# A change to a kernel

A Trainium2 kernel in raw Bass. Each change is traced through the code before it is run; then its result is given, and at the end why.

## The inputs

From the reference program:

~~~python
D_MODEL = 1024
BATCH = 1
SEQ = 512
DEPTH = 2
N_A = DEPTH // 2
N_B = DEPTH - N_A
POOL_WINDOWS = (2, 4, 8, 16)
POOL_GROUP = D_MODEL // len(POOL_WINDOWS)
N_HEADS = 16
HEAD_DIM = 64
N_KV_GROUPS = 4
HEADS_PER_GROUP = N_HEADS // N_KV_GROUPS
CMP_STRIDE = 16
CMP_LEN = 2 * CMP_STRIDE
CMP_HIDDEN = 128
SLC_BLOCK = 64
N_SELECT = 16
WINDOW = 512
Q_BLOCK = 64
N_BRANCH = 3
ROPE_THETA = 500000.0
ROT_DIM = HEAD_DIM // 4
D_FF = 2816
CONV_W = 3
PLE_DIM = 256
EPS = 1e-6
NEG = -1e30
FORCE_SCORE = 1e4
N_Q_HEADS = 8
N_KV_HEADS = 2
GROUP = N_Q_HEADS // N_KV_HEADS
WINDOW_2 = 128
ATTN_BLOCK = WINDOW_2
Q_WIDTH = N_Q_HEADS * HEAD_DIM
KV_WIDTH = N_KV_HEADS * HEAD_DIM
NUM_BUCKETS = 32
MAX_DISTANCE = 128
CONV_CHANNELS = D_MODEL // 2
CONV_WIDTH = 31
EVEN_IN = Q_WIDTH + 2 * KV_WIDTH + 2 * CONV_CHANNELS
EVEN_CAT = Q_WIDTH + CONV_CHANNELS
LRU_WIDTH = D_MODEL
LRU_HEADS = 8
LRU_BLOCK = LRU_WIDTH // LRU_HEADS
LRU_CONV_WIDTH = 4
RG_LRU_C = 8.0
RMS_EPS = 1e-6
LN_EPS = 1e-5
def setup_inputs(seed=0):
    out = dict(first_inputs(seed))
    for name, value in second_inputs(seed + 1).items():
        if name != "x":
            out[name + "_2"] = value
    return out
def setup_inputs(seed=0):
    import zlib
    import numpy as np
    out = dict(_drawn_inputs(seed))
    spreads = {}
    factors = {'norm_kv': 4.431,
     'cmp_pos_k': 8.0,
     'ffn_conv_b': 2.669,
     'norm_ple': 5.079,
     'norm_ffn1_2': 4.685,
     'norm_mix_2': 3.375,
     'norm_ffn2_2': 5.568,
     'attn_sinks_2': 27.675,
     'conv_ln_g_2': 22.066,
     'conv_ln_b_2': 22.727,
     'gate_a_b_2': 47.764,
     'gate_x_b_2': 31.503,
     'norm_final_2': 22.041,
     'conv_b_b_2': 8.0,
     'lru_conv_b_2': 4.387,
     'rel_bias_2': 3.17}
    for name, (base, spread) in spreads.items():
        noise = np.random.default_rng([zlib.crc32(name.encode()), seed]).standard_normal(out[name].shape)
        drawn = base * np.exp(spread * noise) if base else spread * noise
        out[name] = jnp.asarray(drawn.astype(out[name].dtype))
    for name, factor in factors.items():
        out[name] = (out[name] * factor).astype(out[name].dtype)
    return out
~~~

## The kernel

This version passes the check below. Parts that the changes do not touch are left out, as marked.

~~~python
from contextlib import ExitStack
import concourse.bass as bass
import numpy as np
from concourse import mybir
F32 = mybir.dt.float32
F32R = mybir.dt.float32r
BF16 = mybir.dt.bfloat16
I32 = mybir.dt.int32
ALU = mybir.AluOpType
ACT = mybir.ActivationFunctionType
AX = mybir.AxisListType.X
P = 128
T = 512
NT = T // P
D = 1024
ND = D // P
DFF = 2816
NF = DFF // P
HALF_F = NF // 2
SLOT = 16
# ... lines 21 to 23 left out
HD = 64
QK_SCALE = HD ** -0.5
POOL_WINDOWS = (2, 4, 8, 16)
NH = 16
NG = 4
CS = 16
NCMP = T // CS - 1
NC = 32
TAPS = 31
PAD = 3
CC = 4
# ... lines 35 to 64 left out
J0, TILES, SEGS_BEFORE = {}, [], [0]
for _name, _jobs, _tiles, _segs in STAGES:
    J0[_name] = len(TILES)
# ... lines 68 to 73 left out
PREPS = ["up0", "ple0", "kv", "up1", "ple1", "final1", "up2", "mixe", "up3", "up4", "mixo", "up5", "final2"]
GAIN = {"up0": "ffn0", "ple0": "ple0", "kv": "kv", "up1": "ffn1", "ple1": "ple1", "up2": "ffn2", "mixe": "mixe",
        "up3": "ffn3", "up4": "ffn4", "mixo": "mixo", "up5": "ffn5"}
PREP_OF = {n: i for i, n in enumerate(PREPS)}
H_COUNT = {}
_at = 0
for _name in PREPS:
    H_COUNT[_name] = _at
# ... lines 82 to 85 left out
FREE0, _at = {}, 4
for _name, _, _, _ in STAGES:
    FREE0[_name] = _at
    _at += ACC_READS[_name.rstrip("0123456789")]
STAGE_ORDER = []
# ... lines 91 to 100 left out
BAND = P + CS
# ... lines 102 to 108 left out
CS_SHIFTED, CS_DONE = NT + 1 + 2, 2 * NT + 1 + 5 + 1
T_ORDER = (0, 2, 3, 1)
# ... lines 111 to 122 stand in the diff
def use_at(x, kb):
    return sum(NT - k for k in USES[x] if k < kb) * P
# ... lines 125 to 139 left out
def build(nc, a, stop_after=None):
    with ExitStack() as ctx:
        def sb(name, shape, dt=F32, to=ctx):
            return to.enter_context(nc.sbuf_tensor(name, shape, dt))
        def sem(name):
            return ctx.enter_context(nc.semaphore(name))
# ... lines 146 to 153 left out
        h_hi = sb("h_hi", [P, ND, T], F32R)
        h_lo = sb("h_lo", [P, ND, T], F32R)
        w_raw = [sb(f"w_raw{s}", [P, SLOT * P]) for s in range(2)]
        w_hi = [sb(f"w_hi{s}", [P, SLOT * P], F32R) for s in range(2)]
        w_lo = [sb(f"w_lo{s}", [P, SLOT * P], F32R) for s in range(2)]
        vec = sb("vec", [P, NVEC])
        rs = sb("rs", [P, T])
# ... lines 161 to 164 left out
        sq = sb("sq", [P, T])
        silu_g = sb("silu_g", [P, T])
        hid = sb("hid", [P, 2, T])
        ones = sb("ones", [P, P])
        ident = sb("ident", [P, P])
# ... lines 170 to 194 left out
                cw1 = sb("cw1", [P, 2, CS, P], to=sub)
                kvc = sb("kvc", [P, 2, NG * T + 2 * CS], to=sub)
# ... lines 197 to 208 left out
            gates = sb("gates", [P, NT, 48], to=part)
            rs_col = sb("rs_col", [P, NT], to=part)
            cmask = sb("cmask", [P, NT, NC], BF16, to=part)
            cw2 = sb("cw2", [P, 3, HD], to=part)
            cpos_b = sb("cpos_b", [P, 2], to=part)
            rot = sb("rot", [P, P], to=part)
            mask_bf = sb("mask_bf", [P, 2, P], BF16, to=part)
# ... lines 216 to 229 left out
        with ExitStack() as part:
# ... lines 231 to 241 left out
            vz = sb("vz", [P, 2, NT, P], to=part)
            e_rs = sb("e_rs", [P, NT], to=part)
            glu = sb("glu", [P, CC, TAPS - 1 + T], to=part)
            cy = sb("cy", [P, CC, T], to=part)
# ... lines 246 to 250 left out
            sinks = sb("sinks", [P, 8], to=part)
            nsinks = sb("nsinks", [P, 8], to=part)
# ... lines 253 to 261 left out
        bank = [ctx.enter_context(nc.psum_tensor(f"bank{i}", [P, T], F32)) for i in range(8)]
        STAT, CONV_A, CONV_G, MISC, LN = 4, 5, 6, 7, 7
# ... lines 264 to 267 left out
        w_hi_done, w_lo_done = sem("w_hi_done"), sem("w_lo_done")
# ... lines 269 to 271 left out
        acc_free = sem("acc_free")
        x_ready = sem("x_ready")
        h_hi_done, h_lo_done = sem("h_hi_done"), sem("h_lo_done")
        sq_done, sq_added = sem("sq_done"), sem("sq_added")
# ... lines 276 to 284 left out
        pool_u_done, pool_hi_done, pool_lo_done = sem("pool_u_done"), sem("pool_hi_done"), sem("pool_lo_done")
# ... lines 286 to 292 stand in the diff
        gates_done = sem("gates_done")
# ... lines 294 to 306 left out
        kept_a, pv_done = sem("kept_a"), sem("pv_done")
# ... lines 308 to 317 stand in the diff
        lam_vec, lam_act, lgate_done, g_sig = (sem(n) for n in ("lam_vec", "lam_act", "lgate_done", "g_sig"))
# ... lines 319 to 321 left out
        gel_done, y_done, y_hi, y_lo, e_norm, glu_zero = (sem(n) for n in ("gel_done", "y_done", "y_hi", "y_lo", "e_norm", "glu_zero"))
        out_ready, stored = sem("out_ready"), sem("stored")
        fold_set, sq_sum_two = sem("fold_set"), hid[:, 1]
# ... lines 325 to 330 left out
        def col(name, m):
            at = VC[name] + m
            return vec[:, at:at + 1] if isinstance(at, int) else vec[:, bass.ds(at, 1)]
        enabled = STAGE_ORDER if stop_after is None else STAGE_ORDER[:STAGE_ORDER.index(stop_after) + 1]
# ... lines 335 to 339 left out
        def _(sp):
# ... lines 341 to 345 left out
            def load(stage, q, u):
                j = J0[stage] + u
                n = TILES[j] * P
                if j >= 1:
                    sp.wait_ge(w_lo_done, J0[stage] + q - 1)
                sp.dma_start(w_raw[j % 2][:, 0:n], a["w_" + stage][q]).then_inc(w_loaded[j % 2], 16)
            def swap_halves(r):
                sp.wait_ge(acc_free, ROPE_FREE[r])
                for base in (0, HD):
# ... lines 355 to 360 stand in the diff
                n = JOBS_OF[stage]
# ... lines 362 to 367 stand in the diff
                            sp.dma_start(pos_i[:], a["positions"].broadcast_to([P, T])).then_inc(pos_loaded, 16)
                else:
                    pairs(sp, n // 2, lambda i: [load(stage, 2 * i + u, u) for u in range(2)])
            for stage in enabled:
                if stage == "pool":
                    for half in range(2):
                        chunks = slice(half * ND // 2, (half + 1) * ND // 2)
                        sp.dma_start(x[:, chunks], a["x"][:, chunks]).then_inc(x_loaded[half], 16)
                    sp.dma_start(ident[:], a["consts"][:, 0:P]).then_inc(ident_set, 16)
                elif stage in J0:
                    load_all(stage)
                if stage in ("down0", "down1"):
# ... lines 380 to 396 stand in the diff
                    sp.dma_start(relb[:], a["rel_bias"]).then_inc(e_loaded, 16)
                    sp.dma_start(onehot[:], a["onehot"]).then_inc(e_loaded, 16)
                    sp.dma_start(outside[:], a["outside"]).then_inc(e_loaded, 16)
                    sp.dma_start(flip[:], a["consts"][:, 2 * P:3 * P]).then_inc(e_loaded, 16)
                if stage == "einv":
                    sp.wait_ge(diag_vec, 1)
                    sp.dma_start(scratch.ap().rearrange("(h d) -> h d", h=8), diag[:]).then_inc(diag_out, 16)
                    sp.wait_ge(diag_out, 16)
# ... lines 405 to 416 left out
        def _(pe):
            def three(out, wh, wl, mh, ml, first, final):
                pe.matmul(out, wh, mh, start=first, stop=False)
                pe.matmul(out, wh, ml, start=False, stop=False)
                return pe.matmul(out, wl, mh, start=False, stop=final)
            def tile_of(slot, n):
                return w_hi[slot][:, n * P:(n + 1) * P], w_lo[slot][:, n * P:(n + 1) * P]
# ... lines 424 to 451 left out
            def up(n):
                stage = f"up{n}"
                def body(i):
                    for u in range(2):
                        f, slot = 2 * i + u, (J0[stage] + u) % 2
                        pe.wait_ge(w_lo_done, J0[stage] + f + 1)
                        for g in range(2):
                            pe.wait_ge(acc_free, FREE0[stage] + 2 * f + g - 3)
                            for k in range(ND):
                                if u == 0 and g == 0:
                                    pe.wait_ge(h_lo_done, H_COUNT[stage] + k + 1)
# ... lines 463 to 466 left out
                                (stats_of_both if n == 2 else stats)(stage)
# ... lines 468 to 474 stand in the diff
                        pe.wait_ge(w_lo_done, J0[stage] + 4 * i + u + 1)
# ... lines 476 to 484 left out
            def ple(l):
                stage = f"ple{l}"
                pe.wait_ge(x_ready, x_before(stage) + ND - 1)
                def body(i):
                    for u in range(2):
# ... lines 490 to 492 left out
                        for k in range(ND):
                            if u == 0:
                                pe.wait_ge(h_lo_done, H_COUNT[stage] + k + 1)
# ... lines 496 to 499 left out
                        pe.wait_ge(acc_free, FREE0[stage] + 2 * m - 2)
                        pe.wait_ge(p_lo_done, 2 * (l + 1))
                        for k in range(2):
# ... lines 503 to 521 stand in the diff
            def rotate_compressed(width):
                pe.wait_ge(cmp_vec, 2)
                pe.wait_ge(roped, 3)
                pe.matmul(bank[5][:, 0:width], rot[:], hid[:, 0, 0:width], start=True, stop=True).then_inc(rot_done, 1)
            def turn_rs(count):
                pe.wait_ge(rs_done, count)
# ... lines 528 to 571 left out
            def attention_inputs():
# ... lines 573 to 580 left out
                for q in range(2):
                    j = J0["vproj"] + q
                    pe.wait_ge(w_lo_done, j + 1)
                    for kk in range(4):
                        k = 4 * q + kk
                        for t in range(NT):
                            if k == 0:
                                pe.wait_ge(acc_free, FREE0["vproj"] + t - 3)
                            cols = slice(t * P, (t + 1) * P)
                            w = slice(kk * T, (kk + 1) * T)
                            mm = three(bank[t][:], h2_hi[:, k, cols], h2_lo[:, k, cols], w_hi[j % 2][:, w],
                                       w_lo[j % 2][:, w], k == 0, k == ND - 1)
                            if k == ND - 1 or (k == 3 and t == NT - 1):
                                mm.then_inc(seg_done, 1)
# ... lines 595 to 604 stand in the diff
                for i in range(2):
                    for jj in range(CS):
                        blocks = kvc[:, i, 2 * jj:2 * jj + CS * NG * NC + 1:CS]
                        mm = pe.matmul(bank[STAT][:, 256 * i:256 * i + NG * NC + 1], cw1[:, i, jj], blocks,
                                       start=jj == 0, stop=jj == CS - 1)
                    mm.then_inc(cmp_mm, 1)
                pe.wait_ge(acc_free, FREE0["gates"] + 1)
# ... lines 612 to 615 left out
                def cscores(c):
                    pe.wait_ge(roped, 6 + c)
# ... lines 618 to 621 left out
                    mm.then_inc(cs_mm, 1)
                def cmasks():
# ... lines 624 to 630 stand in the diff
                          taps_in[:, 0, PAD:PAD + NG * NC], start=True, stop=True)
                for g in range(NG):
                    at = PAD + g * P
                    mm = pe.matmul(bank[MISC][:, P + g * HD:P + (g + 1) * HD], taps_in[:, 1, at:at + P], cw2[:, 2],
                                   start=True, stop=True)
                mm.then_inc(cmp_mm, 1)
                for q in range(1, 4):
                    def after(n):
# ... lines 639 to 642 left out
                        if n == 7:
                            cscores(4)
# ... lines 645 to 651 stand in the diff
                def compressed_turned():
                    for t in range(NT):
                        pe.wait_ge(cs_vec, CS_DONE + t // 2)
                        for g in range(NG):
                            mm = pe.transpose(bank[4 + t][:, g * P:(g + 1) * P], e4[:, t, g * P:(g + 1) * P], ident[:])
                        mm.then_inc(cs_turned, 1)
                def qk(u, i):
                    s, b, g = unit(u)
                    t = T_ORDER[i]
                    n, cols = (t + 1) * P, slice(t * P, (t + 1) * P)
# ... lines 662 to 739 left out
            def even():
                for q in range(6):
                    dense("ein", q, h_hi, h_lo, h_lo_done, H_COUNT["mixe"],
                          after=lambda n: stats("mixe") if n == 0 else None)
# ... lines 744 to 755 left out
                pe.wait_ge(acc_free, FREE0["einv"])
                pe.wait_ge(diag_vec, 1)
                pe.wait_ge(diag_in, 16)
                for i in range(4):
                    pe.matmul(bank[FLIP_BANKS[i]][:], flip[:], ebias[:, 2 * i:2 * i + 2].rearrange("p h s -> p (h s)"),
                              start=True, stop=True).then_inc(flipped, 1)
                part_of(bank[4][:], ND)
                def turn_values():
# ... lines 764 to 770 stand in the diff
                    lo, n = (0, P) if t == 0 else ((t - 1) * P, 2 * P)
                    cols = slice(2 * P - n, 2 * P)
                    if u == 0 and t == 0:
                        pe.wait_ge(bias_kept, 4)
                        pe.wait_ge(ident_kept, 1)
                        pe.wait_ge(k_kept, 2)
# ... lines 777 to 780 left out
                    pe.matmul(out, ident_r[:], eb_lo[:, u, cols], start=False, stop=False)
                    pe.matmul(out, eq[:, r, t * P:(t + 1) * P], kz[:, half, lo:lo + n], start=False, stop=True).then_inc(qk_done, 1)
                def turn(u, x):
                    if x == 0:
# ... lines 785 to 790 stand in the diff
                            mm = pe.transpose(bank[4 + x][:, to:to + P], eprobs[u % 3][:, t, at:at + P], ident[:])
                    mm.then_inc(turned, 1)
                def pv(u, x):
                    r, half = u // 2, u % 2
                    if half == 0 and x == 0:
# ... lines 796 to 802 stand in the diff
                        mm = pe.matmul(bank[6][:, kb * P:kb * P + n], vz[:, half, kb], eturned[u % 3][:, at:at + n],
                                       start=half == 0 and kb == 0, stop=half == 1 and kb == NT - 1, skip_group_check=True)
                    mm.then_inc(pv_done, 1)
                def taps(first, last):
                    for tap in range(first, min(last, PE_TAPS)):
                        if tap == 0:
                            pe.wait_ge(taps_made, 1)
                            pe.wait_ge(glu_zero, 1)
                            pe.wait_ge(glu_done, CC)
                        mm = pe.matmul(bank[MISC][:], tap_diag[:, tap], glu[:, CC - 1, tap:tap + T], start=tap == 0,
                                       stop=tap == PE_TAPS - 1)
                        if tap == PE_TAPS - 1:
# ... lines 815 to 821 stand in the diff
                        if i:
                            pe.wait_ge(ln_sq, c + 1)
                        mm = pe.matmul(bank[LN][:], ones[:], (cy[:, c], squares_of[c])[i], start=c == 0, stop=c == CC - 1)
# ... lines 825 to 937 left out
        def _(act):
            def split_w(j, count=None, segs=None):
                if j >= n_jobs:
                    return
                act.wait_ge(w_loaded[j % 2], 16 * (j // 2 + 1) if count is None else count)
                if j >= 2:
                    act.wait_ge(seg_done, SEGS_BEFORE[j - 1] if segs is None else segs)
                n = TILES[j] * P
                act.activation(w_hi[j % 2][:, 0:n], w_raw[j % 2][:, 0:n], ACT.Copy).then_inc(w_hi_done, 1)
# ... lines 947 to 1243 left out
            def residual(stage):
                nxt = NEXT_PREP[stage]
                for q in range(4):
                    split_w(J0[stage] + q + 1)
# ... lines 1248 to 1253 stand in the diff
                        root("mixe")
                    if c < 4:
                        act.wait_ge(acc_free, FREE0["ein"] + 2 * c + 2)
# ... lines 1257 to 1264 stand in the diff
                    act.activation(eb_hi[:, 2 * i:2 * i + 2].rearrange("p h s -> p (h s)"), bank[FLIP_BANKS[i]][:], ACT.Copy,
                                   scale=1.0 / QK_SCALE).then_inc(bias_hi, 1)
                split_w(J0["wout1"])
                act.wait_ge(zeroed, 2)
# ... lines 1269 to 1275 stand in the diff
                    act.wait_ge(nmax_done, u + 1)
                    if u >= 3:
                        act.wait_ge(turned, 2 * (u - 2))
                    for t in range(NT):
                        n = P if t == 0 else 2 * P
                        act.activation(eprobs[u % 3][:, t, 2 * P - n:], bank[t][:, 0:n], ACT.Exp, bias=st[:, 1, t:t + 1],
                                       scale=QK_SCALE, accum_out=st[:, 2, t:t + 1]).then_inc(exp_done, 1)
                    act.activation(st[:, 0], st[:, 1], ACT.Exp, bias=sinks[:, u:u + 1]).then_inc(exp_done, 1)
# ... lines 1284 to 1442 left out
        def _(dve):
            def split_w(j, count=None):
                if j >= n_jobs:
                    return
                dve.wait_ge(w_hi_done, j + 1 if count is None else count)
                n = TILES[j] * P
                dve.tensor_tensor(w_lo[j % 2][:, 0:n], w_raw[j % 2][:, 0:n], w_hi[j % 2][:, 0:n].bitcast(F32),
                                  ALU.subtract).then_inc(w_lo_done, 1)
# ... lines 1451 to 1583 left out
            def lo_of_two(m):
                hi, lo = input_of(2, m)
# ... lines 1586 to 1604 left out
            def ple(l):
                stage, nxt = f"ple{l}", NEXT_PREP[f"ple{l}"]
                j0, s0 = J0[stage], SEG0[stage]
                if l == 1:
                    dve.memset(eps_two[:], EPS * EPS).then_inc(fold_set, 1)
                    dve.memset(eps_ones[:], EPS).then_inc(fold_set, 1)
# ... lines 1611 to 1621 stand in the diff
                    u = m % 2
                    dve.wait_ge(seg_done, s0 + 2 * m + 1)
                    dve.tensor_tensor(ple_t[:, u], bank[2 * u][:], rs[:], ALU.mult).then_inc(acc_free, 1)
# ... lines 1625 to 1627 left out
                    dve.wait_ge(acc_free, FREE0[stage] + 2 * m + 2)
# ... lines 1629 to 1642 left out
                dve.scalar_tensor_tensor(out=h2_lo[:, m], in0=x[:, m], scalar=col("kv", m),
                                         in1=h2_hi[:, m].bitcast(F32), op0=ALU.mult, op1=ALU.subtract).then_inc(h2_lo_done, 1)
# ... lines 1645 to 1672 left out
            def rope_start(r, acc):
                if r >= 2:
                    dve.wait_ge(roped, r - 1)
                if r < 5:
                    dve.tensor_tensor(hid[:, r % 2], acc, rs[:], ALU.mult).then_inc(acc_free, 1)
                else:
                    dve.scalar_tensor_tensor(out=hid[:, r % 2], in0=acc, scalar=QK_SCALE, in1=rs[:], op0=ALU.mult,
                                             op1=ALU.mult).then_inc(acc_free, 1)
            def rope_end(r, out):
# ... lines 1682 to 1692 left out
                if r == 4:
                    for half in range(2):
# ... lines 1695 to 1701 stand in the diff
                for half in range(2):
                    src, to = slice(half * HD, (half + 1) * HD), slice((1 - half) * HD, (2 - half) * HD)
# ... lines 1704 to 1714 left out
            def attention_inputs():
# ... lines 1716 to 1723 left out
                for q in range(4):
                    for n in (2 * q, 2 * q + 1):
                        dve.wait_ge(seg_done, SEG0["kproj"] + n + 1)
                        if n < 4:
# ... lines 1728 to 1737 stand in the diff
                                rope_end(r - 2, kT[:, r - 2])
                            rope_start(r, bank[n % 4][:])
                        query_in_lo(n)
                    split_w(J0["kproj"] + q + 2)
# ... lines 1742 to 1747 left out
                for t in range(NT):
                    dve.wait_ge(seg_done, SEG0["vproj"] + t + 2)
                    dve.wait_ge(v_hi_done, t + 1)
                    dve.scalar_tensor_tensor(out=vst[:, t, :, :, HD:P], in0=bank[t][:].rearrange("p (b g d) -> p b g d", b=2, g=NG),
                                             scalar=rs_col[:, t:t + 1], in1=vst[:, t, :, :, 0:HD].bitcast(F32),
# ... lines 1753 to 1759 stand in the diff
                key_lows(3)
                dve.wait_ge(seg_done, SEG0["gates"] + 2)
                dve.tensor_tensor(gates[:], bank[3][:, 0:NT * 3 * NH].rearrange("p (t g) -> p t g", t=NT),
                                  rs_col[:].unsqueeze(2).broadcast_to([P, NT, 3 * NH]), ALU.mult).then_inc(acc_free, 1)
# ... lines 1764 to 1769 left out
                dve.tensor_copy(hid[:, 0, 0:NG * NC], bank[MISC][:, 0:NG * NC]).then_inc(cmp_vec, 1)
                dve.tensor_copy(vcm[:], bank[MISC][:, P:P + NG * HD].rearrange("p (g d) -> p g d", g=NG)).then_inc(cmp_vec, 1)
                for n in range(2 * 4):
                    if n % 2 == 0 and n:
                        split_w(J0["qproj"] + n // 2 + 1)
                    dve.wait_ge(seg_done, SEG0["qproj"] + n + 1)
                    if n == 1:
# ... lines 1777 to 1783 stand in the diff
                query_end(6)
# ... lines 1785 to 1788 left out
            def attention():
                dve.wait_ge(gates_done, 1)
                count = 0
                def step(ins):
# ... lines 1793 to 1881 left out
            def residual(stage):
# ... lines 1883 to 1889 left out
            def final():
# ... lines 1891 to 1895 left out
                for t in range(NT):
                    dve.tensor_scalar(hid[:, 0, t * P:(t + 1) * P], ident[:], rs[:, NT + t:NT + t + 1], None, ALU.mult)\
                        .then_inc(fold_set, 1)
                dve.wait_ge(stat_done, n + 2)
                for m in range(ND):
# ... lines 1901 to 1922 stand in the diff
                    split_w(J0["ein"] + q + 1)
                    if q == 0:
                        norm_factors("mixe")
                    for n in (2 * q, 2 * q + 1):
# ... lines 1927 to 1929 left out
                        dve.tensor_tensor(to, bank[n % 4][:], rs[:], ALU.mult).then_inc(acc_free, 1)
                    if q < 4:
                        dve.wait_ge(glu_sig, q + 1)
                        dve.tensor_tensor(glu[:, q, TAPS - 1:], hid[:, q % 2], taps_in[:, q % 2, PAD:], ALU.mult)\
                            .then_inc(glu_done, 1)
                    if q == 4:
# ... lines 1936 to 1944 stand in the diff
                    rows = slice(half * HD, (half + 1) * HD)
                    dve.tensor_tensor(kz[rows, half], bank[0][rows], rs[rows], ALU.mult).then_inc(k_kept, 1)
                dve.wait_ge(k_kept, 2)
                dve.sem_inc(acc_free, 1)
                for i in range(4):
                    dve.wait_ge(bias_hi, i + 1)
                    pair = slice(2 * i, 2 * i + 2)
# ... lines 1952 to 1958 stand in the diff
                def maxima(u, ts):
                    st = estat[:, u % 2]
                    for t in ts:
                        dve.wait_ge(qk_done, 4 * u + t + 1)
                        dve.tensor_reduce(st[:, 0, t:t + 1], bank[t][:, 0:P if t == 0 else 2 * P], AX, ALU.max, negate=True)\
# ... lines 1964 to 1970 stand in the diff
                    dve.wait_ge(exp_done, 5 * (u + 1))
                    if u >= 2:
                        dve.wait_ge(e_norm, 4 * (u - 1))
                    dve.tensor_tensor(st[:, 2], st[:, 2], st[:, 0], ALU.add).then_inc(fac_done, 1)
                    dve.wait_ge(fac_done, 2 * u + 1)
                    dve.reciprocal(st[:, 3], st[:, 2]).then_inc(fac_done, 1)
                def keep_o(r):
                    dve.wait_ge(o_hi_done, ND + r + 1)
                    dve.tensor_tensor(e_lo[:, r], bank[6][:], e_hi[:, r].bitcast(F32), ALU.subtract)\
                        .then_inc(o_lo_done, 1)
                for u in range(E_UNITS + 4):
# ... lines 1982 to 1988 stand in the diff
                        conv_taps(3, all_taps)
                    else:
# ... lines 1991 to 2001 stand in the diff
                                                     op0=ALU.mult, op1=ALU.add).then_inc(ln_vec, 1)
                    if u == LN_AT[1]:
                        dve.wait_ge(ln_act, 1)
                        dve.reciprocal(rs[:], rs[:]).then_inc(ln_vec, 1)
                        dve.wait_ge(ln_vec, CC + 1)
                        keep_o((u - 4) // 2)
                        for c in range(CC):
                            dve.tensor_tensor(cy[:, c], cy[:, c], rs[:], ALU.mult).then_inc(ln_vec, 1)
                    if u == LN_AT[1] + 1:
                        for c in range(CC):
                            dve.wait_ge(ln_hi, c + 1)
                            dve.tensor_tensor(e_lo[:, CC + c], cy[:, c], e_hi[:, CC + c].bitcast(F32), ALU.subtract)\
                                .then_inc(ln_lo, 1)
            def lam_factors():
                lam = vec[:, VC["lam"]:VC["lam"] + ND]
                count = 0
                def step(ins):
# ... lines 2019 to 2171 left out
        def _(pool):
# ... lines 2173 to 2225 left out
            def attention():
# ... lines 2227 to 2237 left out
                for r in range(4):
                    rows = slice(32 * r, 32 * (r + 1))
                    src = vcm[rows, r % 2::2].unsqueeze(2).broadcast_to([32, 2, 2, HD])
                    hi, to = (vcw[rows, r::4, at:at + HD].rearrange("p (i j) d -> p i j d", i=2) for at in (0, HD))
# ... lines 2242 to 2265 left out
            def even():
                pool.wait_ge(h_lo_done, H_COUNT["mixe"] + 1)
                pool.memset(kz[:], 0.0).then_inc(zeroed, 1)
                pool.memset(vz[:], 0.0).then_inc(zeroed, 1)
                at = VC["cb_w"] + CC - 1
# ... lines 2271 to 2276 stand in the diff
                        e = eprobs[u % 3][:, t, P if t == 0 else 0:]
                        pool.tensor_scalar(e, e, estat[:, u % 2, 3, t:t + 1], 1.0, ALU.mult, ALU.mult).then_inc(e_norm, 1)
# ... lines 2279 to 2345 left out
    half = HD // 8
    for base in (0, HD):
# ... lines 2348 to 2359 left out
        count = np.minimum(np.arange(BAND) + 1, w).astype(np.float32)
# ... lines 2361 to 2365 left out
    end = CS * np.arange(NC) + 2 * CS - 1
# ... lines 2367 to 2402 left out
    cols = lambda v: np.asarray(v).reshape(-1, P).T
# ... lines 2404 to 2428 left out
    kv = a["w_kv"]
# ... lines 2430 to 2442 left out
    glu = np.stack([ga, gb], 1).transpose(0, 2, 1, 3, 4).reshape(4, P, SLOT * P)
# ... lines 2444 to 2451 left out
    gates = np.stack([a["gate_a_w_2"][0], a["gate_x_w_2"][0]])
# ... lines 2453 to 2480 left out
~~~

## The check

Each version is built for the chip and then run in the instruction-level simulator with its race detector on. The run must end, and the outputs must be finite and agree with the reference within bounds. A version can fail by a data race, a semaphore race, a deadlock, NaN or inf, wrong values, a read of memory that it has not written, or a refusal by the build. The simulator fills memory that was never written with NaN and refuses most reads of bytes that still belong to an earlier tile.

## Change 1, to the kernel above

~~~diff
--- before.py
+++ after.py
@@ -111,12 +111,23 @@
 USES = ((0,), (1,), (2, 3))
 SLOTS = 4
 CS_BANKS = (2, 3, 4, 7)
-FLIP_BANKS = (5, 6, 7, 3)
+FLIP_BANKS = (1, 2, 7, 3)
+ACC_BANKS = {1: 5, 2: 6}
+Q_BANKS = (0, 1, 6)
 E_UNITS = 8
 E_SPANS = (4 * P, 3 * P)
 PE_TAPS = 21
-TAPS_AT, TAPS_EACH, LN_AT = 0, 5, (6, 8)
+TAPS_AT, TAPS_EACH, LN_AT = 0, 6, (5, 7)
 UNITS = 2 * NH
+FIRST_TAPS, EIN_TAPS = 8, {2: 8, 3: 8, 4: 8, 5: 7}
+TAP_STEPS = [(1, _t) for _t in range(FIRST_TAPS)]
+for _t in range(TAPS - 1 - FIRST_TAPS):
+    TAP_STEPS += [(1, FIRST_TAPS + _t), (2, _t)]
+TAP_STEPS += [(2, _t) for _t in range(TAPS - 1 - FIRST_TAPS, TAPS - 1)]
+TAP_STEPS += [(CC - 1, _t) for _t in range(PE_TAPS, TAPS)]
+TAP_PLACE = {_s: _i for _i, _s in enumerate(TAP_STEPS)}
+IN_BANK = sum(EIN_TAPS.values()) + 6
+MOVED_AT = {_c: 1 + max(_i for _i, _s in enumerate(TAP_STEPS[:IN_BANK]) if _s[0] == _c) for _c in (1, 2)}
 LAM_STEPS = 18
 def use_span(x):
     return sum(NT - kb for kb in USES[x]) * P
@@ -286,7 +297,6 @@
         aux_loaded, pos_loaded = sem("aux_loaded"), sem("pos_loaded")
         trig_step, sin_done = sem("trig_step"), sem("sin_done")
         h2_hi_done, h2_lo_done = sem("h2_hi_done"), sem("h2_lo_done")
-        kvc_done = sem("kvc_done")
         rot_in, rot_done, cos_mul, sin_mul, roped = (
             [sem("rot_in0"), sem("rot_in1")], sem("rot_done"), sem("cos_mul"), sem("sin_mul"), sem("roped"))
         rs_turned, rs_col_done = sem("rs_turned"), sem("rs_col_done")
@@ -308,10 +318,12 @@
         o_hi_done, o_lo_done = sem("o_hi_done"), sem("o_lo_done")
         e_loaded, diag_mm, diag_vec, diag_out, diag_in, flipped, bias_kept = (
             sem(n) for n in ("e_loaded", "diag_mm", "diag_vec", "diag_out", "diag_in", "flipped", "bias_kept"))
-        glu_sig, glu_done, y_seed, y_tap, y_made = (sem(n) for n in ("glu_sig", "glu_done", "y_seed", "y_tap", "y_made"))
+        glu_sig, glu_done, y_seed, y_tap, y_tap_first, y_made = (
+            sem(n) for n in ("glu_sig", "glu_done", "y_seed", "y_tap", "y_tap_first", "y_made"))
+        y_part, part_of_tap = sem("y_part"), (sq[:], silu_g[:])
         v_turned = sem("v_turned")
         bias_hi, ident_kept, taps_made, zeroed = sem("bias_hi"), sem("ident_kept"), sem("taps_made"), sem("zeroed")
-        k_kept, v_kept, sinks_neg = sem("k_kept"), sem("v_kept"), sem("sinks_neg")
+        k_kept, v_kept = sem("k_kept"), sem("v_kept")
         ln_mm, ln_vec, ln_sq, ln_act, ln_hi, ln_lo = (
             sem(n) for n in ("ln_mm", "ln_vec", "ln_sq", "ln_act", "ln_hi", "ln_lo"))
         r_seed, r_tap, rc_hi, rc_lo = (sem(n) for n in ("r_seed", "r_tap", "rc_hi", "rc_lo"))
@@ -355,6 +367,16 @@
                     low, high = slice(base, base + ROT_HALF), slice(base + ROT_HALF, base + 2 * ROT_HALF)
                     sp.dma_start(partner_of[r % 2][low], hid[high, r % 2]).then_inc(rot_in[r % 2], 16)
                     sp.dma_start(partner_of[r % 2][high], hid[low, r % 2]).then_inc(rot_in[r % 2], 16)
+            def load_attention_tables():
+                for i, n in enumerate(("cmp_w1_k", "cmp_w1_v")):
+                    sp.dma_start(cw1[:, i], a[n]).then_inc(aux_loaded, 16)
+                for i, n in enumerate(("cmp_w2_k", "cmp_w2_k", "cmp_w2_v")):
+                    sp.dma_start(cw2[:, i], a[n]).then_inc(aux_loaded, 16)
+                for i, n in enumerate(("cmp_pos_k", "cmp_pos_v")):
+                    sp.dma_start(kvc[:, i, NG * T:], a[n]).then_inc(aux_loaded, 16)
+                sp.dma_start(rot[:], a["consts"][:, P:2 * P]).then_inc(aux_loaded, 16)
+                sp.dma_start(mask_bf[:], a["mask_bf"]).then_inc(aux_loaded, 16)
+                sp.dma_start(cmask[:], a["cmask"]).then_inc(aux_loaded, 16)
             SWAPS = {("vproj", 1): (0, 1), ("gates", 0): (2, 3), ("qproj", 3): (5, 6), ("wout0", 0): (7, 8),
                      ("wout0", 1): (9, 10, 11, 12)}
             def load_all(stage):
@@ -362,6 +384,8 @@
                 if n < 8 or stage == "ple0":
                     for q in range(n):
                         load(stage, q, q)
+                        if (stage, q) == ("kproj", 1):
+                            load_attention_tables()
                         for r in SWAPS.get((stage, q), ()):
                             swap_halves(r)
                         if stage == "ple0" and q == 4 and "kproj" in enabled:
@@ -380,17 +404,6 @@
                     l = int(stage[-1])
                     sp.wait_ge(hid_done, NF * (l + 1))
                     sp.dma_start(taps_in[:, :, PAD:], a["p"][l]).then_inc(p_loaded, 16)
-                if stage == "ple0" and "kproj" in enabled:
-                    sp.wait_ge(w_lo_done, J0["ple0"] + 4)
-                    for i, n in enumerate(("cmp_w1_k", "cmp_w1_v")):
-                        sp.dma_start(cw1[:, i], a[n]).then_inc(aux_loaded, 16)
-                    for i, n in enumerate(("cmp_w2_k", "cmp_w2_k", "cmp_w2_v")):
-                        sp.dma_start(cw2[:, i], a[n]).then_inc(aux_loaded, 16)
-                    for i, n in enumerate(("cmp_pos_k", "cmp_pos_v")):
-                        sp.dma_start(kvc[:, i, NG * T:], a[n]).then_inc(aux_loaded, 16)
-                    sp.dma_start(rot[:], a["consts"][:, P:2 * P]).then_inc(aux_loaded, 16)
-                    sp.dma_start(mask_bf[:], a["mask_bf"]).then_inc(aux_loaded, 16)
-                    sp.dma_start(cmask[:], a["cmask"]).then_inc(aux_loaded, 16)
                 if stage == "ein":
                     sp.wait_ge(seg_done, SEG0["ein"])
                     sp.dma_start(sinks[:], a["sinks"].broadcast_to([P, 8])).then_inc(e_loaded, 16)
@@ -468,7 +481,7 @@
                 pairs(pe, NF // 2, body, peel=1)
             def down(n):
                 stage, nxt = f"down{n}", NEXT_PREP[f"down{n}"]
-                pe.wait_ge(acc_free, FREE0[stage])
+                pe.wait_ge(acc_free, FREE0[stage] - 2)
                 def body(i):
                     for u in range(4):
                         m, half, slot = 2 * i + u // 2, u % 2, (J0[stage] + u) % 2
@@ -503,19 +516,19 @@
                             mm = three(bank[2 * u + 1][:], *tile_of(slot, ND + k), p_hi[:, k], p_lo[:, k], k == 0, k == 1)
                         mm.then_inc(seg_done, 1)
                 pairs(pe, ND // 2, body, peel=1)
-            def dense(stage, q, hi, lo, ready, base, residual=None, after=None, chunks=ND, banks=4):
+            def dense(stage, q, hi, lo, ready, base, residual=None, after=None, chunks=ND, banks=(0, 1, 2, 3)):
                 j = J0[stage] + q
                 pe.wait_ge(w_lo_done, j + 1)
                 for g in range(2):
                     n = 2 * q + g
                     if residual is None:
-                        pe.wait_ge(acc_free, FREE0[stage] + n + 1 - banks)
+                        pe.wait_ge(acc_free, FREE0[stage] + n + 1 - len(banks))
                     elif n >= 4:
                         pe.wait_ge(x_ready, x_before(residual) + n - 3)
                     for k in range(ND):
                         if n == 0 and k < chunks:
                             pe.wait_ge(ready, base + k + 1)
-                        mm = three(bank[n % banks][:], *tile_of(j % 2, g * ND + k), hi[:, k], lo[:, k], k == 0, k == ND - 1)
+                        mm = three(bank[banks[n % len(banks)]][:], *tile_of(j % 2, g * ND + k), hi[:, k], lo[:, k], k == 0, k == ND - 1)
                     mm.then_inc(seg_done, 1)
                     if after is not None:
                         after(n)
@@ -595,10 +608,9 @@
                 j = J0["gates"]
                 pe.wait_ge(w_lo_done, j + 1)
                 pe.wait_ge(h_lo_done, H_COUNT["kv"] + ND)
-                pe.wait_ge(acc_free, FREE0["gates"] - 1)
                 for k in range(ND):
                     w = slice(k * 3 * NH, (k + 1) * 3 * NH)
-                    mm = three(bank[2][0:3 * NH, :], w_hi[j % 2][:, w], w_lo[j % 2][:, w], h_hi[:, k], h_lo[:, k],
+                    mm = three(bank[6][0:3 * NH, :], w_hi[j % 2][:, w], w_lo[j % 2][:, w], h_hi[:, k], h_lo[:, k],
                                k == 0, k == ND - 1)
                 mm.then_inc(seg_done, 1)
                 pe.wait_ge(acc_free, FREE0["kproj"] + 4)
@@ -624,7 +636,7 @@
                     for t in range(NT):
                         pe.matmul(bank[CS_BANKS[t]][:], mask_bf[:, 0], cmask[:, t].unsqueeze(1).broadcast_to([P, NH, NC]),
                                   start=False, stop=False, skip_group_check=True)
-                dense("qproj", 0, h_hi, h_lo, h_lo_done, H_COUNT["kv"], banks=2)
+                dense("qproj", 0, h_hi, h_lo, h_lo_done, H_COUNT["kv"], banks=Q_BANKS)
                 pe.wait_ge(cmp_act, 6)
                 pe.wait_ge(cmp_vec, 1)
                 pe.matmul(bank[MISC][:, 0:NG * NC], cw2[:, 0:2].rearrange("p a d -> p (a d)"),
@@ -645,7 +657,7 @@
                             cmasks()
                             for c in range(5, ND):
                                 cscores(c)
-                    dense("qproj", q, h_hi, h_lo, h_lo_done, H_COUNT["kv"], after=after, banks=2)
+                    dense("qproj", q, h_hi, h_lo, h_lo_done, H_COUNT["kv"], after=after, banks=Q_BANKS)
             def attention():
                 spare = 1 - J0["wout0"] % 2
                 p_hi_ring, p_lo_ring = w_hi[spare], w_lo[spare]
@@ -764,7 +776,7 @@
                     pe.wait_ge(acc_free, FREE0["einv"] + 2)
                     for t in range(NT):
                         cols = slice(t * P, (t + 1) * P)
-                        mm = pe.transpose(bank[6][:, cols], hid[:, 0, cols], ident[:])
+                        mm = pe.transpose(bank[4][:, cols], hid[:, 0, cols], ident[:])
                     mm.then_inc(v_turned, 1)
                 def qk(u, t):
                     r, half = u // 2, u % 2
@@ -785,6 +797,10 @@
                         pe.wait_ge(e_norm, 4 * (u + 1))
                     if u >= 1:
                         pe.wait_ge(kept_a, 2 * (u - 1) + x + 1)
+                    elif x == 0:
+                        pe.wait_ge(v_kept, 2)
+                    else:
+                        pe.wait_ge(y_tap, MOVED_AT[1])
                     for kb in (2 * x, 2 * x + 1):
                         for t in range(kb, min(kb + 2, NT)):
                             to, at = (kb % 2 * 2 + t - kb) * P, P if t == kb else 0
@@ -796,7 +812,7 @@
                         if r:
                             pe.wait_ge(o_lo_done, ND + r)
                         else:
-                            pe.wait_ge(v_kept, 2)
+                            pe.wait_ge(y_tap, MOVED_AT[2])
                     pe.wait_ge(kept_a, 2 * u + x + 1)
                     for kb in (2 * x, 2 * x + 1):
                         n, at = min(2, NT - kb) * P, x * 4 * P + kb % 2 * 2 * P
@@ -815,7 +831,8 @@
                             mm.then_inc(y_made, 1)
                 def layer_sums(i):
                     if i == 0:
-                        pe.wait_ge(y_tap, 3 * (TAPS - 1) + TAPS - PE_TAPS)
+                        pe.wait_ge(y_tap_first, TAPS - 1)
+                        pe.wait_ge(y_tap, len(TAP_STEPS))
                     else:
                         pe.wait_ge(ln_vec, CC)
                     for c in range(CC):
@@ -1248,6 +1265,15 @@
                     for g in range(2):
                         prepare(nxt, 2 * q + g)
             def even():
+                def first_products(start, end):
+                    for tap in range(start, end):
+                        if tap == 0:
+                            act.wait_ge(glu_zero, 1)
+                            act.wait_ge(sq_added, 9 * (PREP_OF["mixe"] + 1))
+                        if tap >= 2:
+                            act.wait_ge(y_tap_first, tap - 1)
+                        act.activation(part_of_tap[tap % 2], glu[:, 0, tap:tap + T], ACT.Copy, scale=col("cb_w", tap * CC))\
+                            .then_inc(y_part, 1)
                 for c in range(6):
                     split_w(J0["ein"] + c + 1)
                     if c == 0:
@@ -1257,8 +1283,11 @@
                         act.activation(taps_in[:, c % 2, PAD:], taps_in[:, c % 2, PAD:], ACT.Sigmoid).then_inc(glu_sig, 1)
                     if 1 <= c < 4:
                         act.wait_ge(glu_done, c)
-                        act.activation(cy[:, c - 1], glu[:, c - 1, TAPS - 1:], ACT.Identity, bias=col("cb_b", c - 1),
+                        to = cy[:, 0] if c == 1 else bank[ACC_BANKS[c - 1]][:]
+                        act.activation(to, glu[:, c - 1, TAPS - 1:], ACT.Identity, bias=col("cb_b", c - 1),
                                        scale=col("cb_w", (TAPS - 1) * CC + c - 1)).then_inc(y_seed, 1)
+                    if c >= 1:
+                        first_products(6 * (c - 1), 6 * c)
                 act.activation(ident_r[:], ident[:], ACT.Copy).then_inc(ident_kept, 1)
                 for i in range(4):
                     act.wait_ge(flipped, i + 1)
@@ -1269,7 +1298,7 @@
                 act.wait_ge(v_turned, 1)
                 for half in range(2):
                     cols = slice(half * HD, (half + 1) * HD)
-                    act.activation(vz[:, half, :, cols], bank[6][:].rearrange("p (t q) -> p t q", t=NT)[:, :, cols], ACT.Copy)\
+                    act.activation(vz[:, half, :, cols], bank[4][:].rearrange("p (t q) -> p t q", t=NT)[:, :, cols], ACT.Copy)\
                         .then_inc(v_kept, 1)
                 def exps(u):
                     st = estat[:, u % 2]
@@ -1611,11 +1640,11 @@
                     one, two = VC["final1"], VC["ffn2"]
                     dve.tensor_tensor(gain_two[:], vec[:, one:one + ND], vec[:, two:two + ND], ALU.mult).then_inc(fold_set, 1)
                     dve.wait_ge(fold_set, 3)
-                split_w(j0 + 1)
                 for k in range(2):
                     dve.wait_ge(p_hi_done, 2 * l + k + 1)
                     dve.tensor_tensor(p_lo[:, k], taps_in[:, k, PAD:], p_hi[:, k].bitcast(F32), ALU.subtract)\
                         .then_inc(p_lo_done, 1)
+                split_w(j0 + 1)
                 norm_factors(stage)
                 split_w(j0 + 2)
                 for m in range(ND):
@@ -1695,7 +1724,8 @@
                         rows = slice(half * HD, (half + 1) * HD)
                         ins = dve.tensor_tensor(out[rows, :, half, 0:NCMP], t[rows, half::2], c[rows, half::2, 0:NCMP],
                                                 ALU.add)
-                        ins.then_inc(roped if half else kvc_done, 1)
+                        if half:
+                            ins.then_inc(roped, 1)
                 else:
                     dve.tensor_tensor(out, t, c, ALU.add).then_inc(roped, 1)
             def key_lows(r):
@@ -1728,10 +1758,11 @@
                             for half in range(2):
                                 src = slice(half * HD, (half + 1) * HD)
                                 g = 2 * (n % 2) + half
-                                dve.tensor_tensor(kvc[0:HD, n // 2, g * T:(g + 1) * T], bank[n % 4][src], rs[src], ALU.mult).then_inc(kvc_done, 1)
+                                dve.tensor_tensor(kvc[0:HD, n // 2, g * T:(g + 1) * T], bank[n % 4][src], rs[src], ALU.mult)
                                 ins = dve.tensor_tensor(kvc[HD:P, n // 2, g * T:(g + 1) * T - 1], bank[n % 4][src, 1:T],
                                                         rs[src, 1:T], ALU.mult)
-                                ins.then_inc(acc_free if half else kvc_done, 1)
+                                if half:
+                                    ins.then_inc(acc_free, 1)
                         else:
                             r = n - 4
                             if r >= 2:
@@ -1753,7 +1784,7 @@
                                              op0=ALU.mult, op1=ALU.subtract).then_inc(acc_free, 1)
                 key_lows(0)
                 dve.wait_ge(seg_done, SEG0["gates"] + 1)
-                dve.tensor_copy(sq[0:3 * NH], bank[2][0:3 * NH]).then_inc(acc_free, 1)
+                dve.tensor_copy(sq[0:3 * NH], bank[6][0:3 * NH]).then_inc(acc_free, 1)
                 key_lows(1)
                 split_w(J0["qproj"])
                 key_lows(2)
@@ -1777,7 +1808,7 @@
                         rope_end(4, kcT)
                     if n >= 2:
                         query_end(n - 2)
-                    rope_start(n + 5, bank[n % 2][:])
+                    rope_start(n + 5, bank[Q_BANKS[n % len(Q_BANKS)]][:])
                     if 3 <= n < 7:
                         query_lo(2 * (n - 3))
                         query_lo(2 * (n - 3) + 1)
@@ -1901,22 +1932,23 @@
                     dve.scalar_tensor_tensor(out=x[:, m], in0=x[:, m], scalar=col("final2", m), in1=bank[CONV_A][:],
                                              op0=ALU.mult, op1=ALU.mult).then_inc(out_ready, 1)
             def even():
-                todo = [(0, tap) for tap in range(TAPS - 1)]
-                todo += [(c, tap) for tap in range(TAPS - 1) for c in (1, 2)] + [(CC - 1, tap) for tap in range(PE_TAPS, TAPS)]
-                place = {step: i for i, step in enumerate(todo)}
                 tapped_now = 0
-                def conv_taps(count, end=3 * (TAPS - 1)):
+                def conv_taps(count, end=2 * (TAPS - 1)):
                     nonlocal tapped_now
                     count = min(count, end - tapped_now)
-                    for c, tap in todo[tapped_now:tapped_now + count]:
-                        if (c, tap - 1) in place:
-                            dve.wait_ge(y_tap, place[c, tap - 1] + 1)
+                    for i in range(tapped_now, tapped_now + count):
+                        c, tap = TAP_STEPS[i]
+                        if (c, tap - 1) in TAP_PLACE:
+                            dve.wait_ge(y_tap, TAP_PLACE[c, tap - 1] + 1)
                         else:
                             dve.wait_ge(glu_zero, 1)
                             dve.wait_ge(glu_done, c + 1)
                             dve.wait_ge(y_seed, c + 1)
-                        dve.scalar_tensor_tensor(out=cy[:, c], in0=glu[:, c, tap:tap + T], scalar=col("cb_w", tap * CC + c),
-                                                 in1=cy[:, c], op0=ALU.mult, op1=ALU.add).then_inc(y_tap, 1)
+                        held = c in ACC_BANKS and i < MOVED_AT[c]
+                        acc = bank[ACC_BANKS[c]][:] if held else cy[:, c]
+                        out = acc if held and i < MOVED_AT[c] - 1 else cy[:, c]
+                        dve.scalar_tensor_tensor(out=out, in0=glu[:, c, tap:tap + T], scalar=col("cb_w", tap * CC + c),
+                                                 in1=acc, op0=ALU.mult, op1=ALU.add).then_inc(y_tap, 1)
                     tapped_now += count
                 dve.memset(glu[:, :, 0:TAPS - 1], 0.0).then_inc(glu_zero, 1)
                 for q in range(6):
@@ -1936,9 +1968,9 @@
                         dve.wait_ge(e_loaded, 16 * 5)
                         dve.wait_ge(diag_mm, 1)
                         dve.tensor_tensor(diag[:], bank[MISC][0:8, 0:BLOCK_F + 1], outside[:], ALU.add).then_inc(diag_vec, 1)
-                        dve.tensor_scalar(nsinks[:], sinks[:], -1.0, None, ALU.mult).then_inc(sinks_neg, 1)
-                    if q >= 1:
-                        conv_taps(8 if q < 5 else 6)
+                        dve.tensor_scalar(nsinks[:], sinks[:], -1.0, None, ALU.mult).then_inc(diag_vec, 1)
+                    if q in EIN_TAPS:
+                        conv_taps(EIN_TAPS[q])
                 dve.wait_ge(zeroed, 1)
                 dve.wait_ge(seg_done, SEG0["einv"] + 1)
                 for half in range(2):
@@ -1952,7 +1984,7 @@
                     dve.scalar_tensor_tensor(out=eb_lo[:, pair].rearrange("p h s -> p (h s)"), in0=bank[FLIP_BANKS[i]][:],
                                              scalar=1.0 / QK_SCALE, in1=eb_hi[:, pair].rearrange("p h s -> p (h s)").bitcast(F32),
                                              op0=ALU.mult, op1=ALU.subtract).then_inc(bias_kept, 1)
-                conv_taps(5)
+                conv_taps(6)
                 dve.wait_ge(seg_done, SEG0["einv"] + 2)
                 dve.tensor_tensor(hid[:, 0], bank[4][:], rs[:], ALU.mult).then_inc(acc_free, 1)
                 split_w(J0["wout1"])
@@ -1964,7 +1996,7 @@
                             .then_inc(max_done, 1)
                     if NT - 1 in ts:
                         dve.wait_ge(max_done, 4 * u + 4)
-                        dve.wait_ge(sinks_neg, 1)
+                        dve.wait_ge(diag_vec, 2)
                         dve.tensor_scalar(st[:, 1], st[:, 0], QK_SCALE, nsinks[:, u:u + 1], ALU.mult, ALU.min).then_inc(nmax_done, 1)
                 def factor(u):
                     st = estat[:, u % 2]
@@ -1982,7 +2014,7 @@
                     now = u < E_UNITS
                     if now:
                         maxima(u, (0, 1))
-                    all_taps = len(todo) if u >= LN_AT[0] - 1 else 3 * (TAPS - 1)
+                    all_taps = len(TAP_STEPS) if u >= LN_AT[0] - 1 else 2 * (TAPS - 1)
                     if u >= 5 and u % 2 == 1 and u != LN_AT[1] + 1:
                         conv_taps(1, all_taps)
                         keep_o((u - 5) // 2)
@@ -1991,11 +2023,11 @@
                         conv_taps(4, all_taps)
                     if now:
                         maxima(u, (2, 3))
-                    conv_taps(4, len(todo) if u >= LN_AT[0] - 1 else 3 * (TAPS - 1))
+                    conv_taps(4, all_taps)
                     if now:
                         factor(u)
                     if u == LN_AT[0]:
-                        conv_taps(len(todo), len(todo))
+                        conv_taps(len(TAP_STEPS), len(TAP_STEPS))
                         dve.wait_ge(ln_mm, 1)
                         for c in range(CC):
                             dve.scalar_tensor_tensor(out=cy[:, c], in0=bank[LN][:], scalar=-1.0 / (CC * P), in1=cy[:, c],
@@ -2271,6 +2303,14 @@
                 taps = vec[:, at:at + CC * (PE_TAPS - 1) + 1:CC].unsqueeze(2).broadcast_to([P, PE_TAPS, P])
                 pool.tensor_tensor(tap_diag[:], ident[:].unsqueeze(1).broadcast_to([P, PE_TAPS, P]), taps, ALU.mult)\
                     .then_inc(taps_made, 1)
+                pool.wait_ge(glu_zero, 1)
+                pool.wait_ge(glu_done, 1)
+                pool.wait_ge(y_seed, 1)
+                for tap in range(TAPS - 1):
+                    pool.wait_ge(y_part, tap + 1)
+                    if tap:
+                        pool.wait_ge(y_tap_first, tap)
+                    pool.tensor_tensor(cy[:, 0], cy[:, 0], part_of_tap[tap % 2], ALU.add).then_inc(y_tap_first, 1)
                 for u in range(E_UNITS):
                     pool.wait_ge(fac_done, 2 * u + 2)
                     for t in range(NT):
~~~

### Trace

1. The hunks in order.
- Constants: `FLIP_BANKS` (5,6,7,3) becomes (1,2,7,3). New are `ACC_BANKS`, `Q_BANKS` and the `TAP_STEPS` tables. `TAPS_EACH` goes 5 to 6, and `LN_AT` goes (6,8) to (5,7).
- Semaphores: `kvc_done` and `sinks_neg` go; `y_tap_first`, `y_part` and `part_of_tap` (sq, silu_g) come.
- Sync queue: the attention tables load after kproj job 1 instead of after ple0.
- PE: `down` waits FREE0-2. `dense` takes a tuple of banks. Gates use bank 6 and lose one wait. qproj rotates 0,1,6. Values turn in bank 4. `turn`, `pv` and `layer_sums` get new waits.
- ACT: `first_products` into sq/silu_g, seeds for c=1,2 into banks 5 and 6, and vz read from bank 4.
- DVE: p_lo moves before a split. `kvc_done` increments are dropped. Gates are read from bank 6, and qproj from `Q_BANKS`. `conv_taps` uses the new order and accumulates in PSUM. `nsinks` increments `diag_vec`. The even loop limits change.
- Pool: 30 adds into cy[:,0].

2. Tables by hand. TAPS-1 = 30. Indices 0..7 are (1,0..7). For t = 0..21, index 8+2t is (1,8+t) and 9+2t is (2,t). Then come eight (2,22..29), which makes 60, and ten (3,21..30), which makes 70. `IN_BANK` = 31+6 = 37. The last c=1 index below 37 is 36, so MOVED_AT[1] = 37; the last c=2 index is 35, so MOVED_AT[2] = 36. At i=36 the step reads bank 5 and writes cy[:,1]; at i=35 it reads bank 6 and writes cy[:,2]. Steps 37 and 38 use cy alone. The move is consistent.

3. Does `turn(0,1)` or `pv(0,0)` overrun banks 5 and 6? DVE has done 8+8+8+7 = 31 taps in ein and `conv_taps(6)` makes 37, before the values are read. PE waits `y_tap` 37 for bank 5 and 36 for bank 6. No wait of DVE up to there depends on those PE steps, so there is neither overrun nor cycle.

4. Do the seeds arrive in time? DVE at q=2 runs (1,0), waiting `glu_done` 2 and `y_seed` 2. ACT seeds c=1 in its trip c=2 after `glu_done` 2, which DVE gave at q=1. At q=3, (2,0) waits `y_seed` 3, from ACT's trip c=3, whose needs are acc_free FREE0+8 and `glu_done` 3, both issued by DVE before `conv_taps`. No cycle.

5. Channel 0. ACT tap 0 writes sq, tap 1 silu_g, and tap 2 waits `y_tap_first` 1, so Pool's read of sq is over. At tap 29 it waits 28. Pool waits `y_part` tap+1 and `y_tap_first` tap, so consecutive Pool adds are ordered, as the Trainium skill on the GPSIMD engine demands across cores. All Pool operands (cy, sq, silu_g) are in SBUF, so they are legal. `layer_sums(0)` waits `y_tap_first` 30 and `y_tap` 70. Whether `sq_added` reaches 9*8 = 72 depends on left-out lines.

6. Flip banks 1, 2, 7 and 3: PE waits acc_free FREE0["einv"], so all ein reads are over, and `qk` waits `bias_kept` 4. Bank 4: the transposes wait FREE0["einv"]+2, after DVE's copy into hid; ACT reads it and `turn(0,0)` waits `v_kept` 2. Ordered.

7. qproj on (0,1,6). n=2 waits FREE0["qproj"], which covers DVE's gates copy from bank 6. n=3 waits FREE0+1, the read of bank 0. n=7 uses bank 1 and waits FREE0+5, covering n=4's read of it. DVE uses `Q_BANKS[n % 3]`, the same map. What held bank 6 before gates is in left-out lines.

8. Smaller moves. The tables load after kproj job 1, whose load waits `w_lo_done` J0["kproj"], later than the old wait. `diag_vec` 2 comes after `nsinks`, both from DVE in order, and the waits for 1 still mean the diag write. The `kvc_done` removal drops increments only; no printed wait names it. `down`'s weaker wait turns on bank numbers in unprinted lines.

9. The DVE even loop, with `LN_AT` = (5,7), run by hand over `keep_o`. The first site is `if u >= 5 and u % 2 == 1 and u != LN_AT[1] + 1`, with argument (u-5)//2; the second is `if u == LN_AT[1]`, with `keep_o((u - 4) // 2)`.
- Before: u=5 gives 0, u=7 gives 1, u=8 (second site) gives 2, u=9 is excluded, u=11 gives 3. Each r occurs once.
- After: the exclusion is u != 8, which never bites on odd u. u=5 gives 0; u=7 first site gives 1; u=7 second site gives (7-4)//2 = 1 again; u=9 gives 2; u=11 gives 3.
So `keep_o(1)` runs twice, and `o_lo_done` gets five increments instead of four.

10. Is the second `keep_o(1)` harmless? It reads `bank[6]` and rewrites `e_lo[:, 1]`. Its wait, `o_hi_done` ND+2, is already met. PE's `pv(4,0)` (r=2) waits `o_lo_done` ND+2, met by `keep_o(0)` and the first `keep_o(1)`. It may then write bank 6 with start=True. Between the two calls DVE does `conv_taps`, `maxima(7,(2,3))`, `factor(7)`, a wait for `ln_act` and a reciprocal. Does anything hold `pv(4,0)` past the second read? Its other wait is `kept_a` 9, and the turns need `e_norm`, which at the latest depends on `factor(7)`, before the second call. The only DVE increments after it are `ln_vec`, `ln_lo` and this fifth `o_lo_done`; `layer_sums(1)` needs just `ln_vec` CC, given at u=5. Nothing orders the DVE read against the next PE writes, `pv(5, 0)` and `pv(5, 1)`.

11. The surplus also shifts the next wait. `pv(6,0)` (r=3) waits `o_lo_done` ND+3, which the second `keep_o(1)` supplies before `keep_o(2)` at u=9 has read bank 6. PE can overwrite r=2's output while DVE still has to read it. The Trainium skill's PSUM page calls such a PE write with a VectorE read of one bank and quadrant a collision. The low part would also be wrong, but the unordered access comes first.

12. Does it hang before that? The LN path: at u=5 `conv_taps(70,70)` needs `y_seed` 4, which needs the PE taps. With six each, 21 taps are finished in the fourth batch, earlier than before. The ACT lines for that seed are left out, and nothing printed shows a cycle.

13. Weighing: the bank moves and the channel-0 handoff close on printed waits. The doubled `keep_o(1)` does not, and it lies on every schedule. The forecast is a data race on bank 6 between DVE's read and PE's `pv` write; wrong values rank second, and a hang in unprinted lines third.

Verdict before the run: it fails with a data race (chance of passing: 4 in 100).

### Result

The version failed with a data race.

~~~text
PsumBankConflict: PSUM bank conflict (core 0): DVE READ(bank6) and the earlier PE WRITE(bank6) both use PSUM bank 6, partitions 0-31, and nothing orders them: the earlier instruction is PE instruction #7650 and engine DVE is only synchronized with PE instructions through #7639.
Prior Instruction I-6203 :  PE Matmult out=[dt.float32@bank6_set+384:[[512, 128], [1, 128]]] in=[dt.float32@eturned2_set+768:[[896, 128], [1, 128]], dt.float32@vz_set+896:[[1024, 128], [1, 128]]] start_tensor_calc=False stop_tensor_calc=True tile_size=(128, 128) tile_position=(0, 0)  update:S[pv_done]++1
Current Instruction I-14435 : DVE TensorTensor wait:S[o_hi_done]>=10 out=[dt.float32r@e_lo_set+512:[[4096, 128], [1, 512]]] in=[dt.float32@bank6_set:[[512, 128], [1, 512]], dt.float32@e_hi_set+512:[[4096, 128], [1, 512]]] op=AluOpType.subtract  update:S[o_lo_done]++1
~~~

## Trying a fix

Steps 9 to 11 found it. DVE I-14435, waiting `o_hi_done` 10 and writing `e_lo` at 512, is the second `keep_o(1)`; PE #7650 is a matmul of `pv(5, 1)`, r=2. The repair drops the second-site call; the odd-`u` site already covers every r.

~~~diff
--- before.py
+++ after.py
@@ -2037,5 +2037,4 @@
                         dve.reciprocal(rs[:], rs[:]).then_inc(ln_vec, 1)
                         dve.wait_ge(ln_vec, CC + 1)
-                        keep_o((u - 4) // 2)
                         for c in range(CC):
                             dve.tensor_tensor(cy[:, c], cy[:, c], rs[:], ALU.mult).then_inc(ln_vec, 1)
~~~

The odd-`u` site then calls `keep_o` at 5, 7, 9 and 11 for r = 0 to 3, once each, so `o_lo_done` ND + r again means bank 6 was read. At u=7 the call stays ahead of the `ln_act` wait. The new risk is that `keep_o(2)` now follows the `ln_hi` waits of u=8; the order of the left-out ACT lines could make that a cycle, and a later fault could be hidden. A pass is the likelier result. Chance of passing: 80 in 100.

The patched version passed the check.

The run confirms that dropping the second-site call suffices in the simulator; the patched version was not run on a chip. The patch cures the fault and gives up no part of the change. The forecast's "new risk" that `keep_o(2)` "now follows" the `ln_hi` waits is not the patch's: the failing version already had that order, set by `LN_AT`. The exclusion `u != LN_AT[1] + 1` stays, inert at 8.

## Why change 1 failed

Each r may be kept only once, because `o_lo_done` both counts reads of bank 6 and releases the next `pv`. Before the change `LN_AT[1]` was 8, so r=2 was kept there and u=9 was excluded. The change made it odd.

A chip could be harmed too (not run): an overlap raises `PSUM_COLLISION` with wrong data, by the skill's PSUM page. Without overlap, where PE has already written r=2 into bank 6 before the second read, `e_lo[:, 1]` would mix r=2 with r=1.

The trace in hindsight. Step 9 decided it by running both call sites.

Step 10 is false in "The only DVE increments after it": `keep_o(2)` and `keep_o(3)` still raise `o_lo_done` at u=9 and u=11. "this fifth `o_lo_done`" is the third in order, though five in total is right. "needs just `ln_vec` CC" is false: `layer_sums(1)` also waits `ln_sq`.

Step 12 is false in "at u=5 `conv_taps(70,70)` needs `y_seed` 4": the loop's calls reach 60 taps at u=2 and 68 at u=4, so index 60, the first step of channel 3, waits `y_seed` 4 at u=4. By that call at u=5 all 70 are issued and it does nothing. Step 4's list of what ACT's trip c=3 needs is too short: the trip also stands behind the `w_loaded` and `seg_done` waits of `split_w` and the `sq_added` and `y_tap_first` waits of the earlier `first_products`. None of these alters the finding.

Step 11's surplus count is a real second effect of the same extra call, absent from the patched version, which increments once per r. Doubts in steps 5, 7, 8 and 12 rested on left-out lines; the pass of the patched version settles them for the simulator only.

To carry over. When a constant that places work in an unrolled loop changes, list every call site's argument for each trip. A repeated read that carries the increment also raises the count that releases the next writer.
